# A change to a kernel

A Trainium2 kernel in Tile. Each change is traced through the code before it is run; then its result is given, and at the end why.

## The inputs

From the reference program:

~~~python
D_MODEL = 1024
BATCH = 1
SEQ = 256
DEPTH = 2
D_MIX = D_MODEL
HEAD_DIM = 64
N_Q_HEADS = 8
N_KV_HEADS = 2
GQA_GROUP = N_Q_HEADS // N_KV_HEADS
D_ATTN = N_Q_HEADS * HEAD_DIM
D_KV = N_KV_HEADS * HEAD_DIM
WINDOW = 128
ATT_BLOCK = 128
N_BUCKETS = 32
MAX_DISTANCE = 128
D_CONV = D_MIX // 4
CONV_WIDTH = 3
D_SGU = D_MIX // 4
SGU_GROUPS = 4
SGU_GROUP_DIM = D_SGU // SGU_GROUPS
SGU_CHUNK = 128
IN_SPLITS = (D_ATTN, D_KV, D_KV, D_CONV, D_CONV, D_CONV, D_SGU, D_SGU)
D_IN = D_ATTN + 2 * D_KV + 3 * D_CONV + 2 * D_SGU
PEER_HEADS = 8
PEER_TOPK = 16
N_KEYS = 128
N_EXPERTS = N_KEYS * N_KEYS
PEER_QDIM = 256
PEER_HALF = PEER_QDIM // 2
PEER_TOKEN_BLOCK = 128
EPS = 1e-6
NEG_INF = -1e30
kernel_name = "hybrid_conv_swa_sgu_peer_adaln"
_drawn_inputs = setup_inputs
def setup_inputs(seed: int = 0) -> dict:
    key = jax.random.key(seed)
    ks = jax.random.split(key, 20)
    f32 = jnp.float32
    nrm = lambda k, shape, s: jax.random.normal(k, shape, f32) * s
    return {
        "x": nrm(ks[0], (BATCH, SEQ, D_MODEL), 1.0),
        "c": nrm(ks[1], (BATCH, D_MODEL), 1.0),
        "rel_bias": nrm(ks[2], (N_BUCKETS, N_Q_HEADS), 0.5),
        "w_ada": nrm(ks[3], (DEPTH, D_MODEL, 6 * D_MODEL), 0.5 * D_MODEL ** -0.5),
        "b_ada": nrm(ks[4], (DEPTH, 6 * D_MODEL), 0.02),
        "norm1_g": 1.0 + nrm(ks[5], (DEPTH, D_MODEL), 0.02),
        "norm2_g": 1.0 + nrm(ks[6], (DEPTH, D_MODEL), 0.02),
        "w_in": nrm(ks[7], (DEPTH, D_MODEL, D_IN), D_MODEL ** -0.5),
        "q_norm_g": 1.0 + nrm(ks[8], (DEPTH, HEAD_DIM), 0.02),
        "k_norm_g": 1.0 + nrm(ks[9], (DEPTH, HEAD_DIM), 0.02),
        "attn_sink": nrm(ks[10], (DEPTH, N_Q_HEADS), 0.5),
        "conv_w": nrm(ks[11], (DEPTH, CONV_WIDTH, D_CONV), CONV_WIDTH ** -0.5),
        "sgu_w": nrm(ks[12], (DEPTH, SGU_GROUPS, SGU_CHUNK, SGU_CHUNK), SGU_CHUNK ** -0.5),
        "sgu_b": 1.0 + nrm(ks[13], (DEPTH, SGU_GROUPS, SGU_CHUNK), 0.02),
        "out_norm_g": 1.0 + nrm(ks[14], (DEPTH, D_MIX), 0.02),
        "w_out": nrm(ks[15], (DEPTH, D_MIX, D_MODEL), D_MIX ** -0.5),
        "peer_wq": nrm(ks[16], (DEPTH, D_MODEL, PEER_HEADS * PEER_QDIM), D_MODEL ** -0.5),
        "peer_sub_keys": nrm(ks[17], (DEPTH, PEER_HEADS, 2, N_KEYS, PEER_HALF), PEER_HALF ** -0.5),
        "peer_down": nrm(ks[18], (DEPTH, N_EXPERTS, D_MODEL), D_MODEL ** -0.5),
        "peer_up": nrm(ks[19], (DEPTH, N_EXPERTS, D_MODEL), 0.5 * PEER_HEADS ** -0.5),
    }
def setup_inputs(seed=0):
    import zlib
    import numpy as np
    out = dict(_drawn_inputs(seed))
    spreads = {}
    factors = {'norm1_g': 5.384,
     'norm2_g': 8.0,
     'q_norm_g': 8.0,
     'k_norm_g': 8.0,
     'attn_sink': 8.0,
     'sgu_b': 8.0,
     'out_norm_g': 6.218}
    for name, (base, spread) in spreads.items():
        noise = np.random.default_rng([zlib.crc32(name.encode()), seed]).standard_normal(out[name].shape)
        drawn = base * np.exp(spread * noise) if base else spread * noise
        out[name] = __import__('jax').numpy.asarray(drawn.astype(out[name].dtype))
    for name, factor in factors.items():
        out[name] = (out[name] * factor).astype(out[name].dtype)
    return out
~~~

## The kernel

This version passes the check below. Parts that the changes do not touch are left out, as marked.

~~~python
from collections import deque
from contextlib import ExitStack
import concourse.bass as bass
import concourse.tile as tile
from concourse import mybir
from concourse._compat import with_exitstack
from concourse.masks import make_identity
F32 = mybir.dt.float32
F32R = mybir.dt.float32r
F16 = mybir.dt.float16
U32 = mybir.dt.uint32
AF = mybir.ActivationFunctionType
OP = mybir.AluOpType
AX = mybir.AxisListType
P = 128
DEPTH = 2
S = 256
DC = 8
D = 1024
EPS = 1e-6
GATE_SCALE = 2.0 ** 14
# ... lines 22 to 25 left out
RAW = 7
AHEAD = 300
GROUPS = ("q0", "q1", "kv", "sv", "cc", "ch", "cb", "su")
IN_ORDER = ('q0', 'q1', 'kv', 'sv', 'cc', 'ch', 'cb', 'su')
WHOLE_IN = ((0, 1, 2, 3, 4, 5, 6, 7, 8, 9, 10, 11, 12, 13, 14, 15), (0, 1))
WHOLE_PQ = (0, 1)
WHOLE_OUT = ((4, 5), ())
OUT_ORDER = ((4, 5, 1, 0, 2, 6, 7, 3), (4, 5, 0, 3, 2, 1, 6, 7))
PLAN0 = ((5, 'qk_sums'), (7, 'k_norm lg01'), (8, 'exp sm01'), (9, 'v_tok lg00 sm00'), (10, 'lg10 lg11'), (11, 'pt01 pt00 cz'), (12, 'sm11 inv0 sm10 sg'), (13, 'pt10 pt11 pv0 inv1 ao0'), (14, 'cy as0 gs4 pv1 an0'), (15, 'gn4 mix'), (16, 'ao1 as1 sqrt'), (18, 'an1'), (19, 'gs6'), (20, 'gn6'))
# ... lines 35 to 57 stand in the diff
FILL = 1.5
FILL_DOWN = (2.2, 2.1)
EARLY = (112, 116, 96, 100, 64, 68)
SUMS_AT = 5
def token_sets(n):
    out, off = [], 0
    for m in (64, 32, 16, 8):
        if n & m:
            out.append((off, m))
            off += m
    assert off == n and len(out) <= 3
    return out
@with_exitstack
def hybrid_trunk(ctx: ExitStack, tc: tile.TileContext, x_in, c_in, vec_in, w_ada, w_in, w_out, w_pq,
                 keys, down, down_rows, up, rel_bias, sgu_w, sgu_b, out):
    nc = tc.nc
    consts = ctx.enter_context(tc.tile_pool(name="consts", bufs=1))
    stream = ctx.enter_context(tc.tile_pool(name="stream", bufs=1))
    work = ctx.enter_context(tc.tile_pool(name="work", bufs=1))
    psum = ctx.enter_context(tc.tile_pool(name="psum", bufs=1, space=bass.MemoryType.PSUM))
    dram = ctx.enter_context(tc.tile_pool(name="dram", bufs=1, space=bass.MemoryType.DRAM))
# ... lines 79 to 87 left out
    nc.vector.scalar_tensor_tensor(centre, bdiag, -1.0 / 64, ident, op0=OP.mult, op1=OP.add)
# ... lines 89 to 91 left out
    iota2 = consts.tile([P, P, 2], F16, name="iota2")
    nc.gpsimd.iota(iota2, pattern=[[1, P], [0, 2]], base=0, channel_multiplier=0,
                   allow_small_or_imprecise_dtypes=True)
    iota16 = consts.tile([P, 16, 16], F16, name="iota16")
    nc.gpsimd.iota(iota16, pattern=[[1, 16], [0, 16]], base=0, channel_multiplier=0,
                   allow_small_or_imprecise_dtypes=True)
    vec = consts.tile([P, DEPTH, NVEC], F32, name="vec")
# ... lines 99 to 101 left out
    picks = consts.tile([P, S // 4, 2, 4], F16, name="picks")
    parts = consts.tile([P, 2, S], F32, name="parts")
    chosen = consts.tile([P, 2, P], F32, name="chosen")
    pairs = consts.tile([P, 2, S - min(DENSE)], F32, name="pairs")
    fold = [consts.tile([P, S - t], F32, name=f"fold{n}") for n, t in enumerate(DENSE)]
    for n, t in enumerate(DENSE):
# ... lines 108 to 113 stand in the diff
        for s in shape:
            n *= s
        v = flat[:, at:at + n]
        if len(shape) == 2:
            v = v.rearrange("p (a b) -> p a b", b=shape[1])
        elif len(shape) == 3:
            v = v.rearrange("p (a b c) -> p a b c", b=shape[1], c=shape[2])
        return v
# ... lines 122 to 145 left out
    R_ON = [region(at * S, D).bitcast(F16).rearrange("p (k c) -> p k c", k=4) for at in (112, 116)]
    assert max(DENSE) * P <= 88 * S
    R_HX = region(88 * S, DC, S)
    SLOTS_OPEN = [region(at * S, D) for at in (96, 104)]
    SLOTS_UP = [region(at * S, D) for at in (88, 92, 112, 116)]
# ... lines 151 to 153 left out
    R_OH = region(104 * S, 4, S).rearrange("p a b -> p (a b)").bitcast(F16).rearrange(
        "p (h i k) -> p h i k", h=8, i=16)
    R_TE = region(64 * S, 16, S).rearrange("p a b -> p (a b)").bitcast(F16).rearrange(
# ... lines 157 to 161 left out
    jobs = deque()
    ready = deque()
    raws = {}
    cact = region(123 * S, 4, S).rearrange("p a b -> p (a b)")
    nc.sync.dma_start(cact, bass.AP(tensor=c_in.tensor, offset=c_in.offset, ap=[[0, P], [1, D]]))
    nc.sync.dma_start(X, x_in)
    nc.scalar.activation(cact, cact, AF.Silu)
    class Src:
# ... lines 170 to 174 left out
        aside = 0
# ... lines 176 to 179 left out
    def dma_ahead(upto):
        while Src.loaded < min(upto, len(Src.seq)):
            kind, src, raw = Src.seq[Src.loaded]
            if kind == "aside":
                raw = stream.tile([P, D], F32, name="aside", tag=("hi", "lo")[Src.aside % 2], bufs=3)
                Src.aside += 1
            elif kind != "early":
                raw = stream.tile([P, D], F32, name="raw", tag="raw", bufs=RAW)
            if kind == "second":
                Src.later.append((Src.loaded, raw, src))
            else:
                nc.sync.dma_start(raw, src)
            raws[Src.loaded] = raw
            Src.loaded += 1
    fills = deque(), deque()
    def run_fill(budget):
        Src.credit = min(budget, Src.credit + budget)
        while (fills[0] or fills[1]) and Src.credit > 0:
# ... lines 198 to 225 stand in the diff
        n = 8
        if layer == 0 and col < G1:
            n = 1
        ada_end(layer, col, n)
    def ada_end(layer, col, n):
        if (col + 1) % n == 0:
            lo = col + 1 - n
            m = mods[layer][:, lo:lo + n]
            nc.vector.tensor_add(m, m, vec[:, layer, V_ADA + lo:V_ADA + lo + n])
            if lo // 8 in (SC1 // 8, SC2 // 8):
                at = lo % 8 + (V_N1 if lo // 8 == SC1 // 8 else V_N2)
                nc.vector.scalar_tensor_tensor(m, m, 1.0, vec[:, layer, at:at + n], op0=OP.add, op1=OP.mult)
    def load_more(k):
        while Src.loaded < min([len(Src.seq)] + Src.limits) and (Src.ring[Src.loaded + 1] == Src.ring[Src.loaded]
                                             or Src.ring[Src.loaded] <= Src.ring[k + 1] + RAW - 2):
            dma_ahead(Src.loaded + 1)
    def cast_step(late=None):
# ... lines 243 to 246 left out
        while Src.later and Src.ring[Src.later[0][0]] <= Src.ring[k + 1] - 1 + RAW - QUEUE_LAG:
            nc.scalar.dma_start(*Src.later.pop(0)[1:])
        kind, _, arg = Src.seq[k]
        raw = raws.pop(k)
        Src.cast += 1
        if kind == "aside":
            Src.asides.append((k, lambda: ada_chunk(arg[0], arg[1], raw)))
        elif kind == "ada":
            ada_chunk(arg[0], arg[1], raw)
        elif kind in ("whole", "early", "second"):
            ready.append((raw, None))
        else:
            hi = stream.tile([P, D], F32R, name="hi", tag="hi", bufs=3)
            lo = stream.tile([P, D], F32R, name="lo", tag="lo", bufs=3)
            def low():
                if arg is None:
                    nc.vector.tensor_sub(lo, raw, hi.bitcast(F32))
                else:
                    nc.vector.scalar_tensor_tensor(lo, raw, arg, hi.bitcast(F32), op0=OP.mult,
                                                   op1=OP.subtract)
            with tc.high_priority(offset=AHEAD):
                if arg is None:
                    nc.scalar.copy(hi, raw)
                else:
                    nc.scalar.activation(hi, raw, AF.Copy, scale=arg)
                if late is None:
                    low()
                else:
                    late.append(low)
            ready.append((hi, lo))
        load_more(k)
        return True
    def run_aside(least=4):
        if Src.asides and Src.asides[0][0] <= Src.cast - least:
            Src.asides.popleft()[1]()
    def run_late(late):
        while late:
            late.pop(0)()
    def next_chunk(ahead=2, late=None):
        while len(ready) < 1 + ahead and cast_step(late):
            pass
        return ready.popleft()
    mods = [consts.tile([P, 48], F32, name=f"mod{i}") for i in range(DEPTH)]
    def ada(layer, groups, kind="ada"):
        return [(kind, w_ada[layer, p], (layer, p)) for g in groups for p in range(8 * g, 8 * g + 8)]
    def mix(a, b, first=0, last=None):
        last = len(a) if last is None else last
        o, used = list(a[:first]), 0
        for n, t in enumerate(a[first:]):
            o.append(t)
            want = min(len(b), len(b) * (n + 1) // max(1, last - first))
            o += b[used:want]
            used = want
        return o + b[used:]
    def mats(src, layer, n, kind="mat"):
        return [(kind, src[layer, p], None) for p in range(n)]
    seq = []
    for layer in range(DEPTH):
        body = [("whole" if n in WHOLE_IN[layer] else "mat", w_in[layer, n], None) for n in range(16)]
        tail = [("whole" if k in WHOLE_OUT[layer] else "mat", w_out[layer, k], vec[:, layer, V_OG + k:V_OG + k + 1])
                for k in OUT_ORDER[layer]]
        if layer == 0:
            first = []
            for d in range(DC):
                first += [("ada", w_ada[0, o + d], (0, o + d)) for o in (SC1, SH1)]
            head = [("early", b[1], region(at * S, 4, S).rearrange("p a b -> p (a b)"))
                    for b, at in zip(body, EARLY)]
# ... lines 314 to 326 stand in the diff
            un = mix(un, aside[len(ASIDES_AT[layer]):], *ASIDES_UP)
        Src.starts.append(len(seq))
        seq += dn + un
    Src.seq = seq
    for t in seq:
        Src.ring.append(Src.ring[-1] + was if Src.ring else 0)
        was = t[0] not in ("early", "aside")
    Src.ring.append(Src.ring[-1] + was)
    dma_ahead(RAW)
    def products(dst, w, cols, k, start, stop, **kw):
        hi, lo = w
        if lo is None:
# ... lines 339 to 343 left out
    def part(w, whole, d):
        return (whole[:, d, :],) if w[1] is None else (hh[:, 0, d, :S], hh[:, 1, d, :S])
# ... lines 346 to 349 left out
    def bank(tag, bufs):
        return psum.tile([P, 512], F32, name=tag, tag=tag, bufs=bufs)
# ... lines 352 to 355 left out
        ps = bank("g", 2)
# ... lines 357 to 361 left out
        nc.scalar.activation(spare, after, func, scale=0.0, bias=eps)
    def updates(acc, mod, g):
        return [lambda d=d: nc.vector.scalar_tensor_tensor(
            X[:, d, :], acc[d // 2][:, (d % 2) * S:(d % 2 + 1) * S], mod[:, g + d:g + d + 1], X[:, d, :],
            op0=OP.mult, op1=OP.add) for d in range(DC)]
# ... lines 367 to 370 left out
    def inv_rms(ss):
        r = work.tile([P, 2], F32, name="rn", tag="rn", bufs=2)
        rstd(r, ss[:, :2], D)
        return spread(r)[:, :S]
    def scaled(dst, mod, sc, sh, rs, d):
        nc.vector.scalar_tensor_tensor(R_H[:, d, :], X[:, d, :], mod[:, sc + d:sc + d + 1], rs,
                                       op0=OP.mult, op1=OP.mult)
        nc.scalar.activation(dst, R_H[:, d, :], AF.Identity, bias=mod[:, sh + d:sh + d + 1])
    def first_norm():
# ... lines 380 to 386 left out
        scaled(R_HF[:, 0, :], mods[0], SC1, SH1, rs, 0)
        return [lambda d=d: (cast_step(), cast_step(), scaled(R_HF[:, d, :], mods[0], SC1, SH1, rs, d)) if d else None
                for d in range(DC)]
    def bridge(layer, sc, sh, update, late):
        mod = mods[layer]
        w = [next_chunk(ahead=0)[0] for _ in range(2)]
        ps = [bank("ch", 2) for _ in range(2)]
        ss = bank("g", 2)
        nc.scalar.copy(R_U[:, :, S], mod[:, sh:sh + DC])
# ... lines 396 to 408 left out
        for d in range(DC):
            nc.scalar.activation(R_U[:, d, :S], X[:, d, :], AF.Copy, scale=mod[:, sc + d:sc + d + 1])
# ... lines 411 to 421 left out
        r = work.tile([P, 2], F32, name="rn", tag="rn", bufs=2)
        rstd(r, ss[:, :2], D)
# ... lines 424 to 427 left out
        shift = work.tile([P, 2], F32, name="shift", tag="shift", bufs=2)
        y = R_M[:, 1:3, :]
        def outputs():
            nc.scalar.copy(R_M[:, 3, :], rs)
            for j in range(2):
                nc.scalar.copy(shift[:, j:j + 1], ps[j][:, S:S + 1])
# ... lines 434 to 439 left out
        def low(d):
            nc.vector.scalar_tensor_tensor(hh[:, 1, d, :S], R_H[:, d, :], mod[:, sh + d:sh + d + 1],
                                           hh[:, 0, d, :S].bitcast(F32), op0=OP.add, op1=OP.subtract)
# ... lines 443 to 460 left out
    def first_chunks(ps, steps):
        n = 2 * len(ps)
        w = [next_chunk(ahead=0) for _ in range(n)]
        for d in range(DC):
            steps[d]()
# ... lines 466 to 468 left out
    def tables(layer, after=None):
        if after is not None:
            for r in (R_BIAS, R_SW, R_SB):
                nc.scalar.copy(r[:, 0, 0:1], after)
# ... lines 473 to 477 left out
    def tables_rest(layer):
# ... lines 479 to 481 left out
        qg = work.tile([P, 1], F32, name="qg", tag="qg", bufs=1)
        nc.vector.tensor_scalar(qg, vec[:, layer, V_QG:V_QG + 1], 0.125, None, op0=OP.mult)
# ... lines 484 to 489 left out
    def mixing(layer, qg, update=None, late=None):
# ... lines 491 to 497 left out
        def evac(n, ps):
            pair = GROUPS.index(IN_ORDER[n])
# ... lines 500 to 510 left out
        def qk_sums():
            ss = bank("g", 2)
            for b in range(2):
                for c in range(5):
                    at = (b * 4 + c) * 2 if c < 4 else 16 + 2 * b
# ... lines 516 to 535 left out
        def logits(b, kv):
# ... lines 537 to 539 left out
            for c0 in range(0, 4, per):
# ... lines 541 to 545 left out
                for c in range(c0, c0 + per):
                    h, at = 4 * kv + c, (b * 4 + c) * 2 + kv
# ... lines 548 to 550 left out
        def softmax(b, kv):
# ... lines 552 to 556 left out
            for h in range(4 * kv, 4 * kv + 4):
                nc.scalar.activation(ls[b][:, h, :], ls[b][:, h, :], AF.Exp, bias=m[:, 1, h:h + 1],
                                     accum_out=m[:, 3, h:h + 1])
# ... lines 560 to 562 left out
        def p_trans(b, kv):
            for sb in range(b + 1):
# ... lines 565 to 568 left out
                at = kv if b == 0 else 2 + 2 * sb + kv
                nc.scalar.copy(R_PT[:, at, :], ps)
        pvs = {}
        def pv(b, kv):
# ... lines 573 to 575 left out
            for sb in range(b + 1):
                at = kv if b == 0 else 2 + 2 * sb + kv
                nc.tensor.matmul(pvs[b][rows, :], R_VT[:, sb, rows], R_PT[:, at, :], start=(sb == 0),
                                 stop=(sb == b))
        def inv_sum(b):
            nc.scalar.copy(R_RX.rearrange("p c (k i) -> p c k i", k=2),
# ... lines 582 to 586 left out
            nc.scalar.copy(R_RB[:, b, :], ps)
# ... lines 588 to 593 left out
        def attn_sums(b):
# ... lines 595 to 598 left out
            r = work.tile([P, 1], F32, name="ra", tag="ra", bufs=2)
            rstd(r, ps[:, 0:1], 512)
            return r
        def whole_norm(chunks, t, r):
            for c in chunks:
                nc.vector.scalar_tensor_tensor(R_M[:, c, t], R_Y[:, c, t], vec[:, layer, V_OG + c:V_OG + c + 1],
                                               r, op0=OP.mult, op1=OP.mult)
        def attn_norm(b, r):
# ... lines 607 to 613 left out
            for c in range(0, 4, 4 // n):
# ... lines 615 to 617 left out
                nc.scalar.copy(hh[:, 0, cs, t], R_YS[:, cs, t])
                nc.vector.tensor_sub(hh[:, 1, cs, t], R_YS[:, cs, t], hh[:, 0, cs, t].bitcast(F32))
        def sgu_norm():
            ps = bank("g", 2)
            for b in range(2):
                for c in range(2):
                    at = (2 * b + c) * P
                    nc.tensor.matmul(ps[:, at:at + P], R_P[:, 6 + c, b * P:(b + 1) * P], centre,
                                     start=True, stop=True)
            st = work.tile([P, 8], F32, name="st", tag="st", bufs=1)
# ... lines 628 to 633 left out
        def sgu_mix():
            ps = bank("g", 2)
            for c in range(2):
                for b in range(2):
                    at = (2 * c + b) * P
                    for g in range(2):
                        rows = slice(64 * g, 64 * g + 64)
                        nc.tensor.matmul(ps[rows, at:at + P],
# ... lines 642 to 647 left out
        def conv_z():
            nc.vector.tensor_mul(R_Z[:, :, 2:], R_P[:, 8:10, :], R_P[:, 10:12, :])
            for c in range(2):
                wv = lambda j: vec[:, layer, V_CONV + 3 * c + j:V_CONV + 3 * c + j + 1]
                nc.vector.tensor_scalar(R_CV[:, c, :], R_Z[:, c, 0:S], wv(0), None, op0=OP.mult)
                for j in (1, 2):
                    nc.vector.scalar_tensor_tensor(R_CV[:, c, :], R_Z[:, c, j:j + S], wv(j), R_CV[:, c, :],
                                                   op0=OP.mult, op1=OP.add)
        def conv_y():
            nc.vector.tensor_mul(R_Y[:, 4:6, :], R_CV, R_P[:, 12:14, :])
        def group_sums(a):
# ... lines 659 to 664 left out
            r = work.tile([P, 2], F32, name="rg", tag="rg", bufs=2)
            rstd(r, ps[:, :2], 256)
            return r
        def group_norm(a, r):
# ... lines 669 to 674 left out
            nc.scalar.copy(hh[:, 0, cs, :S], R_YS[:, cs, :])
            nc.vector.tensor_sub(hh[:, 1, cs, :S], R_YS[:, cs, :], hh[:, 0, cs, :S].bitcast(F32))
        bufs = {}
        def chunk(n):
            if n % 2 == 0:
                bufs[n // 2] = bank("ch", 2)
            chunk_mm(bufs[n // 2][:, (n % 2) * S:(n % 2 + 1) * S], next_chunk())
# ... lines 682 to 684 left out
        tasks = {
            "qk_sums": qk_sums, "v_tok": v_tok, "k_norm": k_norm, "sg": sgu_norm, "mix": sgu_mix,
# ... lines 687 to 701 left out
        plan = {at: names.split() for at, names in (PLAN0, PLAN1)[layer]}
        def run_tasks(at):
            for name in plan.get(at, ()):
                tasks[name]()
        if layer == 0:
# ... lines 707 to 710 left out
            for n, ps in enumerate(pss):
                evac(n, ps)
        else:
            first = 4
            outputs, second_pair = bridge(layer, SC1, SH1, update, late)
            ps = bank("acc", 4)
            second_pair(ps)
            first_q(*outputs())
# ... lines 719 to 728 stand in the diff
                    evac(n // 2, bufs[n // 2])
            run_tasks(n)
        run_tasks(16)
        acc = [bank("acc", 4) for _ in range(4)]
        late = []
# ... lines 734 to 741 stand in the diff
                manual.enter_context(tc.manual_schedule())
                w = next_chunk()
                cast_step()
                cast_step(late)
            for d in range(DC):
                products(acc[d // 2][:, (d % 2) * S:(d % 2 + 1) * S], w, slice(d * P, (d + 1) * P),
# ... lines 748 to 752 left out
    def retrieval(layer, update, late):
        known.clear()
        T = DENSE[layer]
# ... lines 756 to 764 left out
            for s, v, ix, scr in items:
                nc.vector.max_index(out=ix[:, 8:], in_max=v[:, 8:], in_values=scr)
        def top_keys(b, hps):
            top16([(R_S[:, b, hp, :], R_TS[:, b, hp * 16:(hp + 1) * 16],
                    R_TI[:, b, hp * 16:(hp + 1) * 16].bitcast(U32), R_SCR[:, hp % 2, :P]) for hp in hps])
        best = R_PK[:, 0, :]
# ... lines 771 to 776 stand in the diff
            t = R_TI[:, b, h * 32:(h + 1) * 32].bitcast(U32).rearrange("p (j i) -> p j i", j=2)
            nc.gpsimd.tensor_copy(R_TE[:, b, h], t[:, :, :, None].to_broadcast([P, 2, 16, 16]))
        narrowed = region(99 * S, P).bitcast(F16).rearrange("p (h j i) -> p h j i", h=8, j=2)
        def narrow():
            nc.vector.tensor_copy(narrowed.rearrange("p h j i -> p (h j i)"), R_TI[:, 0].bitcast(U32))
        def cand(b):
# ... lines 783 to 793 left out
        def ranks():
            p, u = pos.bitcast(U32), tmp[:, 0, :]
            nc.vector.tensor_scalar(u.bitcast(U32), p, 3, None, op0=OP.logical_shift_right)
            nc.vector.tensor_copy(tmp[:, 1, :], p)
            nc.vector.tensor_copy(u, u.bitcast(U32))
            p = tmp[:, 1, :]
            nc.vector.tensor_scalar(u, u, 1.0, 0.0, op0=OP.subtract, op1=OP.max)
            nc.vector.scalar_tensor_tensor(u, p, 64.0, u, op0=OP.subtract, op1=OP.max)
            nc.vector.tensor_copy(rank[:, 0], u)
            g = tmp[:, 2, :]
            nc.vector.tensor_scalar(g, p, 15.5, -8.0, op0=OP.is_gt, op1=OP.mult)
            nc.vector.scalar_tensor_tensor(u, u, 1.0, g, op0=OP.add, op1=OP.mult)
# ... lines 806 to 811 left out
        def times(b, j):
            index = R_TE[:, 1, :, j] if b else narrowed[:, :, j, :, None].to_broadcast([P, 8, 16, 16])
            nc.vector.tensor_tensor(R_OH, R_OH, index, op=OP.mult)
# ... lines 815 to 828 left out
        def choose():
            nc.vector.scalar_tensor_tensor(chosen[:, 0, :], sel[:, 1, :], float(P), sel[:, 0, :], op0=OP.mult,
                                           op1=OP.add)
            nc.vector.tensor_copy(chosen[:, 1, :], sel[:, 2, :])
        def to_picks(b):
            ps = bank("g", 2)
            for j in range(3):
                nc.tensor.transpose(ps[:, j * P:(j + 1) * P], sel[:, j, :], ident)
# ... lines 837 to 849 stand in the diff
                for j in range(2):
                    hp = 2 * pair + j
                    at = (2 * b + j) * P
                    nc.tensor.matmul(ps[:, at:at + P], R_QT[:, hp, b * P:(b + 1) * P],
                                     R_KEYS[:, hp, :], start=True, stop=True)
            nc.scalar.copy(R_S[:, :, 2 * pair:2 * pair + 2, :].rearrange("p b h n -> p b (h n)"),
                           ps.rearrange("p (b n) -> p b n", b=2))
            for b in range(2):
                fills[b].append((2.45, lambda b=b: top_keys(b, (2 * pair, 2 * pair + 1))))
        outputs, second_pair = bridge(layer, SC2, SH2, update, late)
        ps = bank("acc", 4)
# ... lines 861 to 863 left out
            nc.scalar.activation(R_QT[:, i, :], y[:, i, :], AF.Identity, bias=shift[:, i:i + 1])
        nc.gpsimd.dma_start(x_dram, X.rearrange("p a b -> p (a b)"))
        shifts = mods[layer][:, SH2:SH2 + DC]
        preload(AF.Gelu, R_H[:, DC - 1, 0:1])
        manual.close()
# ... lines 869 to 880 stand in the diff
                    chunk_mm(ps[:, j * S:(j + 1) * S], next_chunk())
                    run_fill(FILL)
            nc.scalar.copy(R_QT[:, 2 * pair:2 * pair + 2, :].rearrange("p a b -> p (a b)"), ps)
            scores(pair - 1)
        def rest():
            scores(7)
            Src.limits.pop(0)
            for b in (1, 0):
                fill = fills[b]
                if b == 1:
                    for h in range(8):
                        fill.append((0.0, lambda h=h: expand(1, h)))
                else:
                    fill.append((0.3, narrow))
                if b == 1:
                    fill.append((0.0, lambda: Src.limits.clear()))
                fill.append((0.95, lambda b=b: cand(b)))
                for h in (0, 4):
                    fill.append((3.8, lambda h=h: top_cand(range(h, h + 4))))
                fill.append((0.3, exponents))
                fill.append((2.0, ranks))
                for j in range(2):
                    fill.append((1.2, lambda j=j: match(j)))
                    fill.append((1.2 if b else 2.2, lambda b=b, j=j: times(b, j)))
                    fill.append((1.6, lambda j=j: total(j)))
                fill.append((0.7, gate))
                if b == 1:
                    fill.append((0.2, choose))
                fill.append((0.5, lambda b=b: known.append(lambda: to_picks(b))))
        return rest
    def experts(layer, rest):
        T = DENSE[layer]
        TS = S - T
        SETS = token_sets(TS)
        NG = T // 4
        acts = flat[:, :P * T].rearrange("p (i t) -> p i t", t=T)
        R_WHERE, R_DOTS = (region(127 * S, 2, TS)[:, n, :] for n in range(2))
        onehots = {}
        spots = work.tile([P, 4, D], F32, name="spots", tag="hh", bufs=1)
        R_DX = R_SUM = [spots[:, n, :] for n in range(len(SETS))]
        R_DROW = spots[:, 3, :]
        beyond = [region(at * S, D) for at in (80, 84) if at * S >= P * T]
        passing = []
        free = deque([spots[:, n, :] for n in range(len(SETS), 3)] + [region(108 * S, D)] + beyond)
        held = {}
        known_to = [0]
        retired = []
        def release(row):
            if not any(row is r for r in retired):
                free.append(row)
        def dot_rows():
            for half in range(2):
                ps = bank("g", 2)
                for d in range(4):
                    nc.tensor.transpose(ps[:TS, d * P:(d + 1) * P], R_HX[:, 4 * half + d, T:], ident)
                nc.scalar.copy(R_DROW[:TS, half * 512:(half + 1) * 512], ps[:TS, :])
        def dot_spread(s):
            off, n = SETS[s]
            for h in range(P // n):
                nc.gpsimd.dma_start(R_DX[s][h * n:(h + 1) * n, :], R_DROW[off:off + n, :])
        def spread_picks(s):
            off, n = SETS[s]
# ... lines 943 to 948 stand in the diff
                                    float(layer * P * P), None, op0=OP.add)
        def fetch():
            while free and len(held) < min(2 * TS, known_to[0]):
                n = len(held)
                k = n % TS
                held[n] = free.popleft()
                nc.gpsimd.indirect_dma_start(
                    out=held[n], out_offset=None, in_=rows if n >= TS else down_rows[:, :],
                    in_offset=bass.IndirectOffsetOnAxis(ap=R_WHERE[:, k:k + 1].bitcast(U32), axis=0))
        def which(k):
            s = [off <= k < off + n for off, n in SETS].index(True)
            return s, k == SETS[s][0]
        def dot(k):
            row = held[k]
            nc.vector.scalar_tensor_tensor(row, row, 1.0, R_DX[which(k)[0]], op0=OP.mult, op1=OP.mult,
                                           accum_out=R_DOTS[:, k:k + 1])
            release(row)
            fetch()
        def dot_acts(lo, hi):
            nc.scalar.activation(R_DOTS[:, lo:hi], R_DOTS[:, lo:hi], AF.Gelu)
            nc.vector.tensor_mul(R_DOTS[:, lo:hi], R_DOTS[:, lo:hi], pairs[:, 1, lo:hi])
        def add_row(k):
            row, w = held[TS + k], R_DOTS[:, k:k + 1]
            s, first = which(k)
            if first:
                nc.vector.tensor_scalar(R_SUM[s], row, w, None, op0=OP.mult)
            else:
                nc.vector.scalar_tensor_tensor(R_SUM[s], row, w, R_SUM[s], op0=OP.mult, op1=OP.add)
            free.append(row)
            fetch()
# ... lines 979 to 984 left out
        def factors(g):
# ... lines 986 to 990 left out
            for i in range(2):
                nc.scalar.activation(og[0][:, 0, i, :], oh[:, 0, i, :], AF.Copy,
                                     scale=parts[:, 0, t + i:t + i + 1])
                nc.scalar.activation(og[1][:, 0, i, :], oh[:, 0, i, :], AF.Copy,
                                     scale=parts[:, 1, t + i:t + i + 1])
                nc.scalar.activation(og[0][:, 1, i, :], oh[:, 1, i, :], AF.Copy,
                                     scale=parts[:, 0, t + 2 + i:t + 3 + i])
                nc.scalar.activation(og[1][:, 1, i, :], oh[:, 1, i, :], AF.Copy,
                                     scale=parts[:, 1, t + 2 + i:t + 3 + i])
            onehots[g] = on, og
        def gate_mm(g):
            on, og = onehots.pop(g)
# ... lines 1003 to 1009 left out
        def gate_use(g, ps, done):
            v = ps.rearrange("p (t i) -> p i t", t=4)
            a = acts[:, :, 4 * g:4 * g + 4]
            if done < 128:
                nc.scalar.activation(a[:, done:], v[:, done:], AF.Copy, scale=1.0 / GATE_SCALE)
            if done:
                nc.vector.scalar_tensor_tensor(a[:, :done], a[:, :done], 1.0 / GATE_SCALE, v[:, :done],
                                               op0=OP.mult, op1=OP.mult)
        def gelu(pair, ps, tdone):
            i = 2 * pair
            v = ps.rearrange("p (i t) -> p i t", i=2)
            if tdone < T:
                nc.scalar.activation(acts[:, i:i + 2, tdone:], v[:, :, tdone:T], AF.Gelu)
            if tdone:
                tmp = region(120 * S + pair % 2 * 2 * T, 2, T)
                nc.scalar.activation(tmp[:, :, :tdone], v[:, :, :tdone], AF.Gelu)
                return tmp
            return None
        def act_use(pair, tmp, tdone):
            if tmp is not None:
                i = 2 * pair
                a = acts[:, i:i + 2, :tdone]
                nc.vector.tensor_mul(a, a, tmp[:, :, :tdone])
        rows = up.rearrange("l j i c -> (l j i) c")
        def combine(layer, late, dotted):
            qg = None
            jobs = [(0, k) for k in range(dotted, TS)] + [(1, k) for k in range(TS)]
# ... lines 1037 to 1039 left out
            def add(i, d, u):
                nc.tensor.matmul(acc[d // 2][:, (d % 2) * S:(d % 2) * S + T], u[:, d * P:(d + 1) * P], acts[:, i, :],
                                 start=i == 0 and d % 2 == 0, stop=i == 127, skip_group_check=True)
            def folds(d):
                for s, (off, n) in enumerate(SETS):
                    at = (d % 2) * S + T + off
                    nc.tensor.matmul(acc[d // 2][:, at:at + n], R_SUM[s][:, d * P:(d + 1) * P], fold[layer][:, off:off + n],
                                     start=False, stop=True, skip_group_check=True)
            free.extend(SLOTS_UP)
            fetch()
            for i in range(128):
                u = next_chunk()[0]
                while added < min(len(jobs), -(-len(jobs) * (i - F_FIRST + 1) // (F_LAST - F_FIRST))):
                    kind, k = jobs[added]
                    (add_row if kind else dot)(k)
                    added += 1
                    if not kind and k == TS - 1:
                        dot_acts(dotted, TS)
                run_aside()
                if i == 126:
                    while Src.asides:
                        run_aside(1)
                if i == 127 and layer + 1 < DEPTH:
                    cast_step()
                    cast_step(late)
                if i >= 128 - HELD:
                    last.append((i, u))
# ... lines 1067 to 1069 left out
                if i == 120 and layer + 1 < DEPTH:
                    preload(AF.Sqrt, acts[:, i, 0:1])
                if i == 64 * S // T + 5:
                    nc.sync.dma_start(X.rearrange("p a b -> p (a b)"), x_dram)
                if i == 56 * S // T + 4 and layer + 1 < DEPTH:
                    others = tables(layer + 1)
                if i == 124 and layer + 1 < DEPTH:
# ... lines 1077 to 1080 left out
            for d in range(DC):
                for i, u in last:
                    add(i, d, u)
            return updates(acc, mods[layer], G2), qg
        manual.enter_context(tc.manual_schedule())
        begin = None
# ... lines 1087 to 1092 stand in the diff
        make = False
        compared = []
        waiting = []
        pend = deque()
        start = None
        for i in range(128):
            pair, j = divmod(i, 2)
            if j == 0:
                ps = bank("ch", 2)
            chunk_mm(ps[:, j * S:(j + 1) * S], next_chunk(), T, R_HX)
            while waiting:
                g, gp = waiting.pop(0)
                gate_use(g, gp, 2 * pair)
                gdone = g + 1
            if j == 1:
                tdone = 4 * gdone
                pend.append((pair, gelu(pair, ps, tdone), tdone))
                if len(pend) > 1:
                    act_use(*pend.popleft())
            while compared:
                factors(compared.pop(0))
            if make and made < NG:
                compare(made)
                compared.append(made)
# ... lines 1117 to 1127 stand in the diff
                known_at.append((i + PICKS_LAG, known.pop()))
# ... lines 1129 to 1136 stand in the diff
                for g in range(2):
                    compare(g)
                    compared.append(g)
                made = 2
                sent = 0
                free.extend(SLOTS_OPEN)
            elif start is not None and i >= start + FLUSH:
                want = min(NG, -(-NG * (i - FLUSH + 1 - start) // (G_LAST - FLUSH - start)))
                if want < NG and i % 2:
                    want = sent
                while sent < want and not waiting:
                    waiting.append((sent, gate_mm(sent)))
                    sent += 1
                    make = True
            if not retired and begin is not None and len(fills[0]) <= RETIRE:
                retired.extend(passing)
                for row in [row for row in free if any(row is r for r in passing)]:
                    free.remove(row)
            n = i - AHEAD_FIRST
            if 0 <= n < len(AHEAD_AT) and AHEAD_AT[n] >= 28:
                assert not retired
                free.append(region(AHEAD_AT[n] * S, D))
                if AHEAD_AT[n] != KEPT:
# ... lines 1160 to 1173 stand in the diff
                    known_to[0] = 2 * TS
# ... lines 1175 to 1181 stand in the diff
                    assert not left or i < start + FLUSH - 1 or max(left) < due
                while dotted < min(TS, int(due), len(held)):
                    dot(dotted)
                    dotted += 1
                    if dotted == TS:
                        dot_acts(0, TS)
            if start is not None and i % 4 == 3:
                run_aside()
        while pend:
            act_use(*pend.popleft())
        while waiting:
# ... lines 1193 to 1198 stand in the diff
        update, qg = combine(layer, late, dotted)
        return update, late, qg
    def split_halves():
        return work.tile([P, 2, DC, S], F32R, name="hh", tag="hh", bufs=1)
    manual = ExitStack()
    update, late, qg = None, None, None
    for layer in range(DEPTH):
# ... lines 1206 to 1209 left out
    for d in range(DC):
        update[d]()
        if d in OUT_AT:
            at = max([0] + [n + 1 for n in OUT_AT if n < d])
            nc.sync.dma_start(out[:, at:d + 1, :], X[:, at:d + 1, :])
    manual.close()
def _t5_buckets():
# ... lines 1217 to 1219 left out
    return np.where(n < 16, n, np.minimum(large, 31))
def kernel(**inputs):
# ... lines 1222 to 1226 left out
    L = DEPTH
# ... lines 1228 to 1234 left out
    groups = dict(zip(GROUPS, (q_perm[:256], q_perm[256:], np.arange(512, 768), sv, cc, ch, cb, su)))
    in_perm = np.concatenate([groups[g] for g in IN_ORDER])
    def tiles(w):
        k, n = w.shape[1:]
        return np.ascontiguousarray(
            w.reshape(L, DC, P, n // P, P).transpose(0, 3, 2, 1, 4)).reshape(L, n // P, P, D)
# ... lines 1241 to 1250 left out
    bias = np.where(inside[:, None, :], bias, np.float32(-1e30))
    sb = a["sgu_b"].reshape(L, 2, 2, 1, P)
    sb = np.broadcast_to(sb, (L, 2, 2, 64, P)).transpose(0, 2, 3, 1, 4).reshape(L, P, 2, P)
    arrays = {
        "x_t": a["x"][0].T.reshape(DC, P, S).transpose(1, 0, 2),
        "c": a["c"][0],
        "vec": vec,
        "w_ada": a["w_ada"].transpose(0, 2, 1).reshape(L, 48, P, D),
        "w_in": tiles(a["w_in"][:, :, in_perm]),
        "w_out": a["w_out"][:, out_perm, :].reshape(L, DC, P, D),
        "w_pq": tiles(a["peer_wq"]),
        "keys": a["peer_sub_keys"].transpose(0, 4, 1, 2, 3).reshape(L, P, 16, P),
        "down": a["peer_down"].reshape(L, P, P, DC, P).transpose(0, 2, 4, 3, 1).reshape(L, P, P, D),
        "down_rows": a["peer_down"].reshape(L, P, P, D).transpose(0, 2, 1, 3).reshape(L * P * P, D),
        "up": a["peer_up"].reshape(L, P, P, D).transpose(0, 2, 1, 3),
# ... lines 1266 to 1271 left out
    args = [nc.dram_tensor(k, v.shape, mybir.dt.from_np(v.dtype), kind="ExternalInput").ap()
            for k, v in arrays.items()]
    args.append(nc.dram_tensor("out_t", (P, DC, S), F32, kind="ExternalOutput").ap())
# ... lines 1275 to 1278 left out
    return np.ascontiguousarray(y.transpose(1, 0, 2).reshape(D, S).T)[None]
~~~

## The check

Each version is built for the chip and then run in the instruction-level simulator with its race detector on. The run must end, and the outputs must be finite and agree with the reference within bounds. A version can fail by a data race, a semaphore race, a deadlock, NaN or inf, wrong values, a read of memory that it has not written, or a refusal by the build. The simulator fills memory that was never written with NaN and refuses most reads of bytes that still belong to an earlier tile. Tile gives a tile its slot at its first write; tiles of one tag take their slots in the order in which the code first writes them, while other ready work may be reordered; a deadlock over slots is found when the kernel is built.

## Change 1, to the kernel above

~~~diff
--- before.py
+++ after.py
@@ -35,23 +35,25 @@
 PLAN1 = ((5, 'qk_sums k_norm'), (6, 'v_tok'), (7, 'lg10 exp'), (8, 'lg01 lg00 sm00'), (10, 'lg11'), (11, 'sm01 cz'), (12, 'sg'), (13, 'pt00 pt01 sm10 pv0'), (14, 'inv0 ao0 cy pt10'), (15, 'sm11 pt11 inv1 gs4 pv1 as0 ao1 gn4 mix'), (16, 'as1 an0'), (17, 'an1 sqrt'), (20, 'gs6 gn6'))
 G_LAST = 124
 OUT_AT = (3, 5, 6, 7)
-DENSE = (160, 160)
+DENSE = (168, 160)
 QUEUE_LAG = 4
 PICKS_LAG = 2
-WHERE_LAG = 4
-SETS_LAG = (0, 6, 11)
-SETS_KNOWN = 17
+LOWER_LAG = 2
+WHERE_LAG = 3
+SETS_LAG = 6
+SETS_KNOWN = 22
 D_FIRST = 8
 DOT_SLOW = 0.3
-DOT_RATE = (0.9, 0.92)
+DOT_RATE = (0.85, 0.92)
+DOT_FAST = 1.6
 RETIRE = 9
 AHEAD_AT = (8, 12, 16, 36, 40, 44, 48, 52, 56, 60, 64, 68, 100, 28, 32)
 KEPT = 100
-POOL_AT = ((0, 4), (104, 108))
 FLUSH = 6
+FIRST_LOWER = 1
 AHEAD_FIRST = 4
-ASIDES_AT = ((20,) * 6 + (60, 72), ())
-ASIDES_UP = (4, 60)
+ASIDES_AT = ((20,) * 6 + tuple(range(46, 125, 5)), (20,) * 6 + (60, 72))
+ASIDES_UP = (4, 100)
 F_FIRST = 4
 F_LAST = 124
 HELD = 2
@@ -108,6 +110,8 @@
         for off, m in token_sets(S - t):
             nc.vector.tensor_reduce(fold[n][:, off:off + m], ident.rearrange("p (g n) -> p n g", n=m), op=OP.add,
                                     axis=AX.X)
+    pair_in = [dram.tile([S - t, 2, P], F32, name=f"pair_in{n}") for n, t in enumerate(DENSE)]
+    dot_in = [dram.tile([S - t, D], F32, name=f"dot_in{n}") for n, t in enumerate(DENSE)]
     x_dram = dram.tile([P, DC * S], F32, name="x_dram")
     def region(at, *shape):
         n = 1
@@ -198,28 +202,6 @@
             cost, fn = (fills[1] or fills[0]).popleft()
             fn()
             Src.credit -= cost
-    def pool_ada(layer, groups, buffers, shared=0):
-        jobs = [8 * g + p for g in groups for p in range(8)]
-        bufs = [region(at * S, D) for at in buffers]
-        def load(n):
-            if n < len(jobs):
-                nc.gpsimd.dma_start(bufs[n % len(bufs)], w_ada[layer, jobs[n]])
-        def step(n):
-            if n == 0:
-                for m in range(len(bufs)):
-                    load(m)
-            raw, col = bufs[n % len(bufs)], jobs[n]
-            if n % 2 < shared:
-                nc.vector.scalar_tensor_tensor(raw, raw, 1.0, cact, op0=OP.mult, op1=OP.mult,
-                                               accum_out=mods[layer][:, col:col + 1])
-            else:
-                nc.gpsimd.tensor_tensor(raw, raw, cact, op=OP.mult)
-                nc.scalar.activation(raw, raw, AF.Copy, accum_out=mods[layer][:, col:col + 1])
-            load(n + len(bufs))
-        def finish():
-            for g in groups:
-                ada_end(layer, 8 * g + 7, 8)
-        return [lambda n=n: step(n) for n in range(len(jobs))], finish
     def ada_chunk(layer, col, raw):
         nc.vector.scalar_tensor_tensor(raw, raw, 1.0, cact, op0=OP.mult, op1=OP.mult,
                                             accum_out=mods[layer][:, col:col + 1])
@@ -314,13 +296,13 @@
             n = len(head)
             body = head + body[n:]
             body = first[:2] + body[:n] + first[2:] + mix(body[n:], ada(0, [2, 3, 4]))
-        body += tail
+        body += mix(tail[:6], ada(0, [5])) + tail[6:] if layer == 0 else tail
         seq += body + [("whole" if n in WHOLE_PQ else "mat", w_pq[layer, n], None) for n in range(16)]
         dn, un = ([t if n % 2 else ("second", *t[1:]) for n, t in enumerate(mats(w, layer, 128, "whole"))]
                   for w in (down, up))
         for n, at in enumerate(AHEAD_AT):
             dn[AHEAD_FIRST + n] = ("early", dn[AHEAD_FIRST + n][1], region(at * S, D))
-        aside = ada(0, [5], "aside") + ada(1, [2], "aside")
+        aside = ada(1, [0, 1, 2, 3, 4] if layer + 1 < DEPTH else [5], "aside")
         for n, at in reversed(tuple(enumerate(ASIDES_AT[layer]))):
             dn.insert(at, aside[n])
         if layer + 1 < DEPTH:
@@ -719,10 +701,7 @@
             manual.close()
             evac(1, ps)
         other_form(layer)
-        steps, finish = pool_ada(1, [3, 4], POOL_AT[1], 1) if layer else ([], None)
         for n in range(2, 16):
-            for step in steps[len(steps) * (n - 2) // 14:len(steps) * (n - 1) // 14]:
-                step()
             if n >= first:
                 chunk(n)
                 if n % 2 == 1:
@@ -734,8 +713,6 @@
         for n, k in enumerate(OUT_ORDER[layer]):
             if n == 4:
                 nc.gpsimd.dma_start(R_KEYS, keys[layer])
-                if finish is not None:
-                    finish()
             if n < 7:
                 w = next_chunk()
             else:
@@ -771,6 +748,7 @@
         pos = R_PK[:, 1, :]
         rank = R_PK[:, 2, :].bitcast(F16).rearrange("p (j n) -> p j n", j=2)
         tmp = R_PK[:, 3:6, :]
+        R_HIGH = region(110 * S, P).bitcast(F16).rearrange("p (b t) -> p b t", b=2)
         sel = R_PK[:, 6:9, :]
         red = R_PK[:, 9, :]
         def expand(b, h):
@@ -837,13 +815,13 @@
             t = slice(b * P, (b + 1) * P)
             at = picks[:, b * P // 4:(b + 1) * P // 4]
             g = ps[:, 2 * P:3 * P]
-            high = tmp[:, 0, :].bitcast(F16)[:, :P]
+            high = R_HIGH[:, b, :]
             nc.scalar.activation(high, g, AF.Copy, scale=GATE_SCALE)
             nc.scalar.copy(parts[:, 0, t], high)
             nc.scalar.copy(at[:, :, 1, :], ps[:, P:2 * P].rearrange("p (g t) -> p g t", t=4))
-            nc.vector.tensor_copy(at[:, :, 0, :], ps[:, 0:P].rearrange("p (g t) -> p g t", t=4))
-            nc.vector.scalar_tensor_tensor(parts[:, 1, t], g, GATE_SCALE, high,
-                                           op0=OP.mult, op1=OP.subtract)
+            nc.scalar.copy(at[:, :, 0, :], ps[:, 0:P].rearrange("p (g t) -> p g t", t=4))
+            return lambda: nc.vector.scalar_tensor_tensor(parts[:, 1, t], g, GATE_SCALE, high, op0=OP.mult,
+                                                          op1=OP.subtract)
         def scores(pair):
             ps = bank("g", 2)
             for b in range(2):
@@ -869,12 +847,7 @@
         for d in range(DC):
             nc.scalar.activation(R_HX[:, d, :], R_H[:, d, :], AF.Identity, bias=shifts[:, d:d + 1])
         Src.limits = [Src.starts[layer] + AHEAD_FIRST + n for n in (10, 13)]
-        steps, finish = pool_ada(1, [0, 1] if layer == 0 else [5], POOL_AT[0])
         for pair in range(1, 8):
-            for step in steps[len(steps) * (pair - 1) // 7:len(steps) * pair // 7]:
-                step()
-            if pair == 7:
-                finish()
             if pair > 1:
                 ps = bank("ch", 2)
                 for j in range(2):
@@ -943,6 +916,17 @@
             for h in range(P // n):
                 nc.gpsimd.dma_start(pairs[h * n:(h + 1) * n, :, off:off + n],
                                     chosen[T - P + off:T - P + off + n, :, h * n:(h + 1) * n])
+        def spread_rest():
+            nc.gpsimd.dma_start(pair_in[layer], chosen[T - P:, :, :])
+            nc.gpsimd.dma_start(dot_in[layer], R_DROW[:TS, :])
+            for s in range(1, len(SETS)):
+                off, n = SETS[s]
+                for c in range(2):
+                    src = pair_in[layer][off:off + n, c, :].rearrange("t (h k) -> h t k", k=n)
+                    nc.gpsimd.dma_start(pairs[:, c, off:off + n], src)
+                src = dot_in[layer][off:off + n, :]
+                src = bass.AP(tensor=src.tensor, offset=src.offset, ap=[[0, P // n]] + list(src.ap))
+                nc.gpsimd.dma_start(R_DX[s], src)
         def where(s):
             off, n = SETS[s]
             nc.vector.tensor_scalar(R_WHERE[:, off:off + n].bitcast(U32), pairs[:, 0, off:off + n],
@@ -1087,6 +1071,7 @@
         dotted = 0
         due = 0.0
         known_at = []
+        lower = []
         shown = 0
         gdone = 0
         made = 0
@@ -1117,11 +1102,17 @@
                 made += 1
             make = False
             if i == 0:
+                for n in range(min(FIRST_LOWER, len(fills[0]))):
+                    fills[0].popleft()[1]()
                 rest()
             if i == 2:
                 dot_rows()
             if i == 4:
                 dot_spread(0)
+            if begin is not None and i == begin + WHERE_LAG:
+                where(0)
+                known_to[0] = SETS[0][1]
+                fetch()
             if start is None:
                 run_fill(FILL_DOWN[layer] if begin is None else FILL_DOWN[layer] - 1.2 * DOT_SLOW)
             if known:
@@ -1129,8 +1120,10 @@
                 if begin is None:
                     begin = i
                     spread_picks(0)
+            while lower and lower[0][0] <= i:
+                lower.pop(0)[1]()
             while known_at and known_at[0][0] <= i:
-                known_at.pop(0)[1]()
+                lower.append((i + LOWER_LAG, known_at.pop(0)[1]()))
                 shown += 1
             if start is None and shown == 2:
                 start = i + 1
@@ -1160,14 +1153,8 @@
                     passing.append(free[-1])
                 fetch()
             if begin is not None:
-                if i == begin + WHERE_LAG:
-                    where(0)
-                    known_to[0] = SETS[0][1]
-                    fetch()
-                for s in range(1, len(SETS)):
-                    if i == begin + SETS_LAG[s]:
-                        spread_picks(s)
-                        dot_spread(s)
+                if i == begin + SETS_LAG:
+                    spread_rest()
                 if i == begin + SETS_KNOWN:
                     for s in range(1, len(SETS)):
                         where(s)
@@ -1175,7 +1162,7 @@
                     free.append(R_DROW)
                     fetch()
                 if i >= begin + D_FIRST:
-                    due += DOT_SLOW if start is None else DOT_RATE[layer]
+                    due += DOT_RATE[layer] if start is not None else DOT_SLOW if fills[0] else DOT_FAST
                 if start is not None and i < start + FLUSH:
                     left = [k for k in held if k >= dotted and any(held[k] is r for r in passing)]
                     due = max(due, min(max(left) + 1, dotted + 2) if left else 0)
@@ -1193,6 +1180,7 @@
             g, gp = waiting.pop(0)
             gate_use(g, gp, 128)
         assert made == sent == NG
+        print('layer', layer, 'begin', begin, 'start', start, 'dotted', dotted, 'held', len(held))
         if dotted < TS:
             dot_acts(0, dotted)
         late = []
~~~

### Trace

1. Hunks in order.
 - Constants: `DENSE` becomes (168, 160). New: `LOWER_LAG`, `DOT_FAST`, `FIRST_LOWER`, longer `ASIDES_AT`. `WHERE_LAG` 4→3, `SETS_LAG` is now a scalar 6, `SETS_KNOWN` 22.
 - New DRAM tiles `pair_in{n}`, `dot_in{n}`.
 - `pool_ada` and its call sites go. `ada(0, [5])` joins the body, and layer 1's groups become asides (tags hi/lo).
 - New `R_HIGH = region(110 * S, P)`. `to_picks` writes it and returns a lambda holding the low-part subtraction.
 - New `spread_rest` goes through DRAM.
 - Experts loop: one lower fill before `rest()`, `where(0)` moved earlier in the body, a `lower` list, one `spread_rest`, a new `due` rate, a print.

2. Do the `DENSE` shapes fit? Layer 0 gives TS = 88, and `token_sets(88)` is (0,64), (64,16), (80,8): three sets, so its assert holds. Layer 1 gives 96: (0,64), (64,32). `assert max(DENSE) * P <= 88 * S` reads 21504 <= 22528. `beyond` for layer 0 keeps only 84, since 84*256 = 21504 equals P*T while 80*256 = 20480 is below it. The gelu scratch ends at 30720 + 4*168 = 31392, below `cact` at 123*256 = 31488. The space closes.

3. Does every column of `mods` still have a writer? Layer 0: SC1 and SH1 in `first`, groups 2, 3, 4 in the body mix, group 5 mixed with `tail[:6]`. Layer 1: layer 0's `aside` holds 40 chunks (groups 0 to 4). `ASIDES_AT[0]` has 6 + 16 = 22 entries; the other 18 go into `un` through `mix(..., 4, 100)`. Layer 1's own list has 8 chunks of group 5 and 8 positions. `ada_chunk` calls `ada_end` itself, so the removed `finish()` takes no addition with it. Covered.

4. Can asides exhaust hi/lo? The first six take three slots in each tag. `run_aside` starts once `start` is set, at i % 4 == 3, while new ones enter every five positions from 46. Costs put `begin` near 12 and `start` near 36: about 25 units of upper fills at 2.2, then about 40 of lower ones at 1.84. Consumption at 39, 43, 47 keeps pace. These are estimates, because the earlier credit is not exact; no cycle is shown.

5. Does `spread_rest` address correctly? Old: `pairs[h*n+t, c, off+k] = chosen[T-P+off+t, c, h*n+k]`. New: source `"t (h k) -> h t k"` with n = 16 is [8,16,16], in order h, t, k, against destination [128,16]. Flat order gives partition h*16+t, column k: the same map. For `R_DX[s]`, the zero-step outer dimension of 8 over 16 rows matches partition h*16+t. Source and destination have equal element counts but different ranks; no printed line shows the builder accepting or refusing that. The DRAM writes are on the same queue as the reads, and the Trainium skill's DMA page says two DMAs on one queue are not ordered, so tracked completion waits carry this. `x_dram` already uses such tracking; the hand-built AP keeps `src.tensor`.

6. Is `R_DROW` safe? `dot_in` reads it at begin+6, and it joins `free` only at begin+22. The later gather is an ordinary write after a read in the same tile. Closed.

7. Is `g` in PSUM still alive when the lambda runs? The lambda runs two iterations after `to_picks`. Tag "g" has two slots; `dot_rows` used both at i = 2, and gate matmuls begin no earlier than start+6. No printed allocation in the gap forces reuse. Operands: one PSUM input and one SBUF F16 input on VectorE are legal by the Trainium skill's PSUM page, which allows at most one PSUM tensor input.

8. Who owns the bytes of `R_HIGH` between its write and the delayed read? `region(at, ...)` takes `flat[:, at:at + n]`, so `R_HIGH` is words 28160..28287. Half b = 0 is 28160..28223, half b = 1 is 28224..28287. `R_OH` is 104*S..108*S, ending at 27648: clear. But the pool has `free = deque([spots[:, n, :] for n in range(len(SETS), 3)] + [region(108 * S, D)] + beyond)`. `region(108 * S, D)` is words 27648..28671 and contains all of `R_HIGH`. Does the timing keep them apart?

9. Run the upper block with begin = B.
 - i = B: `known_at.append((i + PICKS_LAG, known.pop()))`, due at B+2; `spread_picks(0)`.
 - i = B+2: `to_picks(1)` runs; ScalarE writes `high = R_HIGH[:, 1, :]` and copies it to `parts[:, 0, t]`. The lambda enters `lower` with B+2+2 = B+4.
 - i = B+3: `where(0)`, `known_to[0] = 64`, `fetch()`. Earlier fetches did nothing, as `known_to[0]` was 0. In layer 0 `range(3, 3)` is empty, so the first `free.popleft()` returns `region(108 * S, D)`, and an indirect DMA writes a row of `down_rows` on every partition. In layer 1 it is the second popped; the loop drains `free` far below 64.
 - i = B+4: the lambda computes `g * GATE_SCALE - high` from words that now hold the gathered row. The first dot is at B+8 or later, so the row is still there.
 Before the change the subtraction followed at once, with `high` in `tmp`, so the gap is new.

10. Could a tracked dependency save it? All accesses are to the one `flat` tile, and dependencies follow code order: ACT write, gather after it, DVE read after the gather. The order is enforced and wrong, so this is no race.

11. What value results? `down_rows` is f32, normal scaled by 2^-5. Read as F16, each word gives a top half near 1 in size and a bottom half of near-random mantissa bits. A random 16-bit pattern has exponent 31 with probability 1/32. Dense tokens 128..167 cover 40 columns, so 20 bottom halves on 128 partitions: 2560 values, about 80 of them NaN or inf. On a chip they would enter `parts[:, 1, t]`; `factors` would multiply one-hots by them as the scale (0 * NaN is NaN), and the gate matmul, `acts` and output would follow.

12. Block b = 0 has the same hazard: `R_HIGH[:, 0, :]` is also written into a pool row that may be held, spoiling a dot. Secondary.

13. Does the passing-row assert fire? It needs the passing rows dotted by start+5. Two forced dots per iteration after `start`, and before it 1.6 once `fills[0]` is empty, bear on it; exact counts rest on fill credit. Possible only, as is the rank question of step 5.

14. Forecast: a build refusal would come earlier but no line establishes one. The overwrite in steps 8 to 11 holds on every schedule in both layers, and the reinterpreted f32 bits give NaN on the way to the output.

Verdict before the run: it produces NaN or inf (chance of passing: 4 in 100).

### Result

The version produced NaN or inf.

~~~text
NonfiniteError: arena_91 has 262 nan elements, 1.59912109375%
~~~

## Trying a fix

Step 9 found it: `R_HIGH` shares words with the gathered row at `region(108 * S, D)`. `arena_91`'s 262 NaN among 16384 elements match one 128 by 128 F16 half. The delayed subtraction needs an undisturbed copy, which `parts[:, 0, t]` holds; `tmp` can again serve briefly.

~~~diff
--- before.py
+++ after.py
@@ -749,5 +749,4 @@
         rank = R_PK[:, 2, :].bitcast(F16).rearrange("p (j n) -> p j n", j=2)
         tmp = R_PK[:, 3:6, :]
-        R_HIGH = region(110 * S, P).bitcast(F16).rearrange("p (b t) -> p b t", b=2)
         sel = R_PK[:, 6:9, :]
         red = R_PK[:, 9, :]
@@ -816,11 +815,11 @@
             at = picks[:, b * P // 4:(b + 1) * P // 4]
             g = ps[:, 2 * P:3 * P]
-            high = R_HIGH[:, b, :]
+            high = tmp[:, 0, :].bitcast(F16)[:, :P]
             nc.scalar.activation(high, g, AF.Copy, scale=GATE_SCALE)
             nc.scalar.copy(parts[:, 0, t], high)
             nc.scalar.copy(at[:, :, 1, :], ps[:, P:2 * P].rearrange("p (g t) -> p g t", t=4))
             nc.scalar.copy(at[:, :, 0, :], ps[:, 0:P].rearrange("p (g t) -> p g t", t=4))
-            return lambda: nc.vector.scalar_tensor_tensor(parts[:, 1, t], g, GATE_SCALE, high, op0=OP.mult,
-                                                          op1=OP.subtract)
+            return lambda: nc.vector.scalar_tensor_tensor(parts[:, 1, t], g, GATE_SCALE, parts[:, 0, t],
+                                                          op0=OP.mult, op1=OP.subtract)
         def scores(pair):
             ps = bank("g", 2)
@@ -1095,4 +1094,6 @@
                 if len(pend) > 1:
                     act_use(*pend.popleft())
+            while compared and lower:
+                lower.pop(0)[1]()
             while compared:
                 factors(compared.pop(0))
~~~

`parts[:, 0, t]` is the exact F32 copy of `high`, needs no new space and lies outside the row pool, so both blocks are safe. A hidden fault is mended too: `factors(0)` and `factors(1)` run one iteration after `to_picks(0)`, before its lambda two iterations later would fill `parts[:, 1, t]`. The lambda now runs first. The build already accepted `spread_rest`; its values and the passing rows remain the risk. Chance of passing: 77 in 100.

The patched version passed the check.

The run confirms the three hunks together, in the simulator only, since the patched version was not run on a chip. They cure the fault: the subtraction reads `parts[:, 0, t]`, and `tmp` holds `high` only within `to_picks`. The delay stays for the upper block; the lower block's is cut from two iterations to one. No run tested the hunk before `factors` alone, so its need rests on code order. Two readings rest on left-out lines: that `arena_91` is the tile behind `flat`, which its name and the element count suggest, and that `factors` sets `t` to `4 * g`.

## Why change 1 failed

The rule comes from the code: a value read later must not share words with a row that can be handed out meanwhile. Before the change the subtraction consumed `high` at once from `tmp`.

The second rule is that a deferred write must come, in code order, before its first reader. Tile keeps the order in which the code issues a read and a write, so a late write is not waited for. `factors` for groups 0 and 1 would have read `parts[:, 1, 0:8]` ahead of the lower lambda: written by no printed line before then in layer 0, left over from layer 0 in layer 1. Before the change `to_picks(0)` filled these columns itself.

A chip would be harmed by both, since the accesses in their code order already give the wrong values.

The trace in hindsight. Steps 8 and 9 decided the failure: the overlap of words, and the gather at B+3 between the write at B+2 and the read at B+4. Step 11's 80 counts only the dense columns; the reported 262 fits the whole operand, with 64 low halves on each of 128 partitions, of which about 256 would be NaN or inf.

The trace missed the order of `factors` and the lower lambda: it followed the delay for the upper block only.

The run settles step 5's question: the build took the copies of unequal rank. Step 12's write into a row that may be held is gone with `R_HIGH`. Step 13's assertion is evaluated while the kernel is built, and the failing version reached the simulator, so it did not fire there; nor does it stop the patched version. Step 4 rested on estimated timings.

To carry over. When a change defers the read of a temporary in a hand-sliced arena, compare its word range with every slot that a pool can hand out before that read, and step through the iterations in between. Do the same for what the deferred instruction writes: find its first reader, for each block.
